# A change to a kernel

A Trainium2 kernel in raw Bass. Each change is traced through the code before it is run; then its result is given, and at the end why.

## The inputs

From the reference program:

~~~python
D_MODEL = 1024
BATCH = 1
SEQ = 256
DEPTH = 1
DEC_BATCH = 1
DEC_SEQ = 512
PAST_LEN = 128
HEAD_DIM = 64
N_ATTN_HEADS = 8
ATTN_WIDTH = N_ATTN_HEADS * HEAD_DIM
HYENA_WIDTH = D_MODEL - ATTN_WIDTH
HYENA_ORDER = 2
SHORT_CONV = 3
FILTER_EMB = 33
FILTER_BANDS = (FILTER_EMB - 1) // 2
FILTER_HIDDEN = 64
FAST_DECAY_PCT = 0.3
SLOW_DECAY_PCT = 1.5
DECAY_TARGET = 1e-2
DILATED_PATTERNS = ((128, 1), (512, 4), (2048, 16))
N_EXPERTS = 16
EC_CAPACITY = 2
D_EXPERT = 2816
NORM_EPS = 1e-6
MASK_VALUE = -1e30
IN_WIDTH = 3 * ATTN_WIDTH + 3 * HYENA_WIDTH
kernel_name = 'hymba_longnet_hyena_ec_encoder'
_drawn_inputs = setup_inputs
def setup_inputs(seed: int = 0) -> dict:
    key = jax.random.key(seed)
    ks = jax.random.split(key, 24)
    nrm = lambda k, shape, scale: jax.random.normal(k, shape, jnp.float32) * scale
    gain = lambda k, shape: 1.0 + 0.02 * jax.random.normal(k, shape, jnp.float32)
    return {
        'x_prompt': nrm(ks[0], (BATCH, SEQ, D_MODEL), 1.0),
        'x_sample': nrm(ks[1], (DEC_BATCH, DEC_SEQ, D_MODEL), 1.0),
        'norm_mix_g': gain(ks[2], (DEPTH, D_MODEL)),
        'w_in': nrm(ks[3], (DEPTH, D_MODEL, IN_WIDTH), D_MODEL ** -0.5),
        'short_w': nrm(ks[4], (DEPTH, SHORT_CONV, 3 * HYENA_WIDTH), SHORT_CONV ** -0.5),
        'short_b': nrm(ks[5], (DEPTH, 3 * HYENA_WIDTH), 0.02),
        'filt_w1': nrm(ks[6], (DEPTH, FILTER_EMB, FILTER_HIDDEN), FILTER_EMB ** -0.5),
        'filt_b1': nrm(ks[7], (DEPTH, FILTER_HIDDEN), 0.1),
        'filt_w2': nrm(ks[8], (DEPTH, FILTER_HIDDEN, FILTER_HIDDEN), FILTER_HIDDEN ** -0.5),
        'filt_b2': nrm(ks[9], (DEPTH, FILTER_HIDDEN), 0.1),
        'filt_w3': nrm(ks[10], (DEPTH, FILTER_HIDDEN, FILTER_HIDDEN), FILTER_HIDDEN ** -0.5),
        'filt_b3': nrm(ks[11], (DEPTH, FILTER_HIDDEN), 0.1),
        'filt_w4': nrm(ks[12], (DEPTH, FILTER_HIDDEN, HYENA_ORDER * 2 * HYENA_WIDTH), 0.1 * FILTER_HIDDEN ** -0.5),
        'filt_freq': gain(ks[13], (DEPTH, FILTER_HIDDEN)),
        'hyena_skip': nrm(ks[14], (DEPTH, HYENA_ORDER, HYENA_WIDTH), 1.0),
        'attn_out_g': gain(ks[15], (DEPTH, ATTN_WIDTH)),
        'hyena_out_g': gain(ks[16], (DEPTH, HYENA_WIDTH)),
        'w_out': nrm(ks[17], (DEPTH, D_MODEL, D_MODEL), D_MODEL ** -0.5),
        'norm_ffn_g': gain(ks[18], (DEPTH, D_MODEL)),
        'w_router': nrm(ks[19], (DEPTH, D_MODEL, N_EXPERTS), D_MODEL ** -0.5),
        'w_gate': nrm(ks[20], (DEPTH, N_EXPERTS, D_MODEL, D_EXPERT), D_MODEL ** -0.5),
        'w_up': nrm(ks[21], (DEPTH, N_EXPERTS, D_MODEL, D_EXPERT), D_MODEL ** -0.5),
        'w_down': nrm(ks[22], (DEPTH, N_EXPERTS, D_EXPERT, D_MODEL), D_EXPERT ** -0.5),
        'final_g': gain(ks[23], (D_MODEL,)),
    }
def setup_inputs(seed=0):
    import zlib
    import numpy as np
    out = dict(_drawn_inputs(seed))
    spreads = {}
    factors = {'filt_freq': 6.315,
     'attn_out_g': 4.315,
     'hyena_out_g': 4.484,
     'norm_ffn_g': 4.434,
     'final_g': 2.902}
    for name, (base, spread) in spreads.items():
        noise = np.random.default_rng([zlib.crc32(name.encode()), seed]).standard_normal(out[name].shape)
        drawn = base * np.exp(spread * noise) if base else spread * noise
        out[name] = jnp.asarray(drawn.astype(out[name].dtype))
    for name, factor in factors.items():
        out[name] = (out[name] * factor).astype(out[name].dtype)
    return out
~~~

## The kernel

This version passes the check below. Parts that the changes do not touch are left out, as marked.

~~~python
import math
from contextlib import ExitStack
import numpy as np
import concourse.bass as bass
from concourse import mybir
F32 = mybir.dt.float32
F32R = mybir.dt.float32r
BF16 = mybir.dt.bfloat16
U32 = mybir.dt.uint32
ALU = mybir.AluOpType
ACT = mybir.ActivationFunctionType
AX = mybir.AxisListType
P = 128
D = 1024
KD = D // P
W = 512
HEADS, DH = 8, 64
L_PROMPT, L_SAMPLE = 256, 512
TOKENS = L_PROMPT + L_SAMPLE
TILES = TOKENS // P
FIRST_TILE = (0, L_PROMPT // P)
# ... lines 22 to 25 left out
FILTER_EMB, FILTER_HID, ORDER = 33, 64, 2
# ... lines 27 to 35 left out
UNIT_W = D * CW // P
# ... lines 37 to 51 left out
def group_of(tile):
    return 0 if tile < FIRST_TILE[1] else 1
def encoder(nc, t, out_prompt, out_sample):
    xn_dram = nc.dram_tensor("xn_rows", [TOKENS, D], F32).ap()
    y_dram = nc.dram_tensor("y_rows", [TOKENS, D], F32).ap()
    with ExitStack() as ctx:
        def sem(name):
            return ctx.enter_context(nc.semaphore(name))
# ... lines 60 to 76 left out
        ident = sb("ident", [P, P])
        gbc = sb("gbc", [P, D])
# ... lines 79 to 96 left out
        x = view(xreg, 0, (TILES, D))
        hT = view(hreg, 0, (KD, TOKENS))
        wbuf = [view(wreg, 16 * s, (KD, W)) for s in range(2)]
        attn = view(areg, 0, (TILES, W))
        hrow = [view(areg, 4 * s, (D,)) for s in range(2)]
        uv = view(vreg, 0, (TILES, W))
        qT = view(breg, 0, (4, TOKENS))
        kT = view(breg, 12, (4, TOKENS))
        vrow = view(breg, 24, (TILES, W))
        bias = view(breg, 36, (HEADS, BIAS_W))
        s_sb = [view(breg, 64 + 2 * s, (W,)) for s in range(2)]
        p_sb = [view(breg, 68 + 2 * s, (W,)) for s in range(2)]
        pT = [view(breg, 72 + 2 * s, (4, P)) for s in range(2)]
        feats = view(breg, 64, (TOKENS,), FILTER_EMB)
        mlp_y = view(breg, 67, (TOKENS,), FILTER_HID)
        mlp_k = view(breg, 70, (TOKENS,), FILTER_HID)
        mlp_w = view(breg, 73, (3, FILTER_HID), FILTER_HID)
        mlp_b = view(breg, 74, (4,), FILTER_HID)
        junk1 = view(breg, 76, (D,))
        hid = view(breg, 92, (TOKENS,), FILTER_HID)
        x12 = view(breg, 0, (2, TILES, W))
        fwd = [view(breg, 24, (4, 2, L_PROMPT // 2)), view(breg, 28, (4, 4, L_SAMPLE // 2))]
        inv = [view(breg, 44, (2, 1, L_PROMPT)), view(breg, 46, (2, 2, L_SAMPLE))]
        sink = view(breg, 62, (W,))
        decay = view(breg, 64, (TILES, W))
        kf = [view(breg, 54, (4, 1, W)), view(breg, 76, (4, 2, W))]
# ... lines 123 to 125 left out
        ab = [view(hreg, 16, (2, 2, W)), view(hreg, 0, (2, 4, W))]
        ysum = [view(hreg, 16, (4, 1, W)), view(hreg, 0, (4, 2, W))]
        odd_sums = view(xreg, 16, (2, 2, W))
        uspec = view(wreg, 8, (4, W))
        w4 = view(wreg, 0, (2, ORDER, W), FILTER_HID)
        w4b_skip = view(gbc, 0, (ORDER, W), FILTER_HID + 1)
# ... lines 132 to 134 left out
        def by_rows(unit, kind):
            return unit.rearrange("p (k c) -> p k c", c=(D if kind == "d" else CW))
        xg = view(xreg, 0, (D,), SLOTS)
        ysc = view(xreg, 4, (D,), SLOTS)
# ... lines 139 to 154 left out
        idx_scatter = view(xreg, 22.5, (1,), SLOTS).bitcast(U32)
        gate_now = view(xreg, 22.75, (1,), SLOTS)
        yfin = view(hreg, 0, (TILES, D))
        bank = [ctx.enter_context(nc.psum_tensor(f"bank{i}", [P, 512], F32)) for i in range(8)]
# ... lines 159 to 165 stand in the diff
        ssq_done, msq_done, root_done = sem("ssq_done"), sem("msq_done"), sem("root_done")
        mlp_mm, mlp_pre, mlp_sin = sem("mlp_mm"), sem("mlp_pre"), sem("mlp_sin")
        h_row, h_turned, h_act, h_dve = (sem(n) for n in ("h_row", "h_turned", "h_evac_act", "h_evac_dve"))
        qk_mm, qk_act, qk_dve = sem("qk_mm"), sem("qk_evac_act"), sem("qk_evac_dve")
        v_mm, v_act, v_dve = sem("v_mm"), sem("v_evac_act"), sem("v_evac_dve")
        score_mm, biased, exp_done = sem("score_mm"), sem("biased"), sem("exp_done")
        pt_mm, pt_done, pv_mm, attn_row = sem("pt_mm"), sem("pt_done"), sem("pv_mm"), sem("attn_row")
        u_mm, u_act, u_dve, pads = sem("u_mm"), sem("u_raw_act"), sem("u_raw_dve"), sem("pads")
        conv_mid, conv_done, u_turned = sem("conv_mid"), sem("conv_done"), sem("u_turned")
        ut_act, ut_dve = sem("u_row_act"), sem("u_row_dve")
        w4_done = sem("w4_done")
        job_mm, job_odd, job_read, y_done = sem("job_mm"), sem("job_odd_sums"), sem("job_read"), sem("y_done")
        attn_normed, attn_turned, mix_act = sem("attn_normed"), sem("attn_turned"), sem("mix_evac_act")
        hy_normed, hy_turned, mix_dve = sem("hy_normed"), sem("hy_turned"), sem("mix_evac_dve")
        out_mm, res_done, y_init = sem("out_mm"), sem("residual_done"), sem("y_init")
        xn_row, xn_turned, xn_act, xn_dve, xn_out = (sem(n) for n in ("xn_row", "xn_turned", "xn_evac_act", "xn_evac_dve", "xn_out"))
        logit_mm, logit_off, logit_exp, aff_done = (sem(n) for n in ("logit_mm", "logit_off", "logit_exp", "aff_done"))
        affT_mm, chosen, chosen_mm, chosen_done = (sem(n) for n in ("affT_mm", "chosen", "chosen_mm", "chosen_done"))
        raw_in = [sem(f"raw_in{s}") for s in range(RAW_RING)]
        hi_done, lo_done, unit_mm = sem("hi_done"), sem("lo_done"), sem("unit_mm")
        pool_step, gathered, scattered, gate_set = (sem(n) for n in ("pool_step", "gathered", "scattered", "gate_set"))
        xe_mm, xe_hi, xe_done = sem("xe_mm"), sem("xe_hi"), sem("xe_done")
        silu_done, h_done, h_turned2 = sem("silu_done"), sem("h_done"), sem("expert_h_turned")
        hs_hi, hs_done, ysc_done = sem("hs_hi"), sem("hs_done"), sem("ysc_done")
        yfin_in = [sem(f"yfin_in{i}") for i in range(TILES)]
        fin_row, out_done = sem("fin_row"), sem("out_done")
        N_X, N_MIX, N_HY, N_FFN, N_FIN = 0, 6, 12, 18, 24
# ... lines 193 to 197 left out
        LAST_A = JOBS.index(("A", 3, 1)) + 1
        def through(kind, q):
            return max(n + 1 for n, job in enumerate(JOBS) if job[:2] == (kind, q))
        def half_tiles(q):
            return GROUP_LEN[HY[q][0]] // P // 2
        def ys_before(q):
# ... lines 204 to 209 stand in the diff
            return tok0, GROUP_LEN[g], BIAS_OFF - (tile - FIRST_TILE[g]) * P
        def every_second(buf, col0, tile):
            start = col0 + (tile - tile % 2) * P + tile % 2
# ... lines 213 to 215 left out
        def _(sp):
            def load_x(i):
                g = group_of(i)
# ... lines 219 to 238 stand in the diff
                sp.dma_start(convw[:, n, :], t["short_w"][0, n].rearrange("(c p) -> p c", p=P),
                             allow_slow_non_contiguous=True).then_inc(consts_in, 16)
            sp.dma_start(convw[:, 3, :], t["short_b"][0].rearrange("(c p) -> p c", p=P),
                         allow_slow_non_contiguous=True).then_inc(consts_in, 16)
            sp.dma_start(wrt[:, :, :], t["w_router"][0].rearrange("(k p) e -> p k e", p=P)).then_inc(consts_in, 16)
            sp.wait_ge(qk_mm, 4)
            load_chunk(2)
            sp.wait_ge(qk_mm, 8)
            load_chunk(3)
            sp.wait_ge(v_mm, TILES)
            load_chunk(4)
# ... lines 250 to 260 left out
            sp.dma_start(w4b_skip[0:FILTER_HID], w4_src[:, :, 1, :]).then_inc(w4_in, 16)
            sp.dma_start(w4b_skip[FILTER_HID:FILTER_HID + 1], t["hyena_skip"]).then_inc(w4_in, 16)
            sp.wait_ge(u_mm, 4)
            load_chunk(5)
            sp.wait_ge(u_mm, 8)
            sp.dma_start(w4[:, 0], w4_src[:, :, 0, :]).then_inc(w4_in, 16)
            w_out = t["w_out"][0].rearrange("(k p) n -> p k n", p=P)
            sp.wait_ge(u_mm, 12)
            sp.dma_start(wbuf[1], w_out[:, :, 0:W]).then_inc(w_in_sem[1], 16)
            sp.wait_ge(job_mm, LAST_A)
            sp.dma_start(gbc[:, 0:W], t["attn_out_g"][0].partition_broadcast(P)).then_inc(gain_in, 16)
            sp.dma_start(gbc[:, W:D], t["hyena_out_g"][0].partition_broadcast(P)).then_inc(gain_in, 16)
            sp.wait_ge(job_read, through("U", 3))
            for i in range(TILES - 2, TILES):
                load_x(i)
            sp.wait_ge(y_done, ys_before(4))
            sp.dma_start(wbuf[0], w_out[:, :, W:D]).then_inc(w_in_sem[0], 16)
# ... lines 278 to 287 left out
            for n in range(RAW_RING):
                if n == 7:
                    sp.wait_ge(ssq_done, N_FFN)
# ... lines 291 to 293 left out
            sp.dma_start(gbc[:, :], t["norm_ffn_g"][0].partition_broadcast(P)).then_inc(gain_in, 16)
            for i in range(TILES):
# ... lines 296 to 298 left out
                sp.dma_start(xn_dram[i * P:(i + 1) * P, 0:W], attn[:, i, :]).then_inc(xn_out, 16)
                sp.dma_start(xn_dram[i * P:(i + 1) * P, W:D], uv[:, i, :]).then_inc(xn_out, 16)
            sp.dma_start(gbc[:, :], t["final_g"].partition_broadcast(P)).then_inc(gain_in, 16)
# ... lines 302 to 312 left out
            for i in range(TILES):
                g = group_of(i)
                dst = (out_prompt, out_sample)[g][0, (i - FIRST_TILE[g]) * P:(i - FIRST_TILE[g] + 1) * P, :]
# ... lines 316 to 321 left out
        def _(pe):
            def filter_layer(n):
                if n == 0:
                    pe.wait_ge(mlp_in, 16 * 8)
                else:
                    pe.wait_ge(mlp_sin, n)
                for g in range(2):
                    lo, n_pos = FIRST_TILE[g] * P, GROUP_LEN[g]
                    lhsT = mlp_w[0:FILTER_EMB, 0, :] if n == 0 else mlp_w[:, n, :]
                    rhs = (feats if n == 0 else hid)[:, lo:lo + n_pos]
                    mm = pe.matmul(bank[6 + g][0:FILTER_HID, 0:n_pos], lhsT, rhs, start=True, stop=True)
                mm.then_inc(mlp_mm, 1)
            def turn(rows, b, turned):
                for half in range(2):
# ... lines 336 to 350 stand in the diff
                b = 2 * (r % 2)
                for k in range(KD):
                    lhsT = wbuf[c % 2][:, k, m * P:(m + 1) * P]
                    pe.matmul(bank[b][:, 0:L_SAMPLE], lhsT, hT[:, k, L_PROMPT:TOKENS],
                              start=(k == 0), stop=(k == KD - 1))
                    mm = pe.matmul(bank[b + 1][:, 0:L_PROMPT], lhsT, hT[:, k, 0:L_PROMPT],
                                   start=(k == 0), stop=(k == KD - 1))
                mm.then_inc(done, 1)
            pe.wait_ge(h_act, TILES)
            pe.wait_ge(h_dve, TILES)
            for c in range(2):
                pe.wait_ge(w_in_sem[c], 16)
# ... lines 363 to 370 stand in the diff
                    pe.wait_ge(v_act if i % 2 == 0 else v_dve, i // 2)
                for k in range(KD):
                    mm = pe.matmul(bank[4 + i % 2][:, :], hT[:, k, i * P:(i + 1) * P], wbuf[0][:, k, :],
# ... lines 374 to 383 left out
            def turn_probs(u):
# ... lines 385 to 388 left out
                for j in range(n_keys // P):
                    mm = pe.transpose(cols(2 + u % 2, 4, P)[:, j, :], p_sb[u % 2][:, j * P:(j + 1) * P], ident[:, :])
# ... lines 391 to 413 left out
            def turn_u(r):
                pe.wait_ge(conv_done, r + 1)
                if r >= 2:
                    pe.wait_ge(ut_act, r - 1)
                    pe.wait_ge(ut_dve, r - 1)
                for i in range(TILES):
                    mm = pe.transpose(cols(4 + 2 * (r % 2) + i // 3, 4, P)[:, i % 3, :],
                                      every_second(uc[r % 2], 2 * group_of(i), i), ident[:, :])
                    if i % 3 == 2:
                        mm.then_inc(u_turned, 1)
# ... lines 424 to 426 left out
            for r in range(NU):
                c = 3 + r // 4
                if r % 4 == 0:
                    pe.wait_ge(w_in_sem[c % 2], 16 * (c // 2 + 1))
# ... lines 431 to 447 stand in the diff
                    for odd in range(2):
                        h_cols = every_second(hid, 0, tile0 + 2 * at_tile + odd)
                        zero_lag = at_tile == 0 and odd == 0
                        pe.matmul(bank[b + 2 * odd][:, :], h_cols, w4[:, 0, o, :], start=True, stop=not zero_lag)
                        if zero_lag:
                            pe.matmul(bank[b][:, :], zsel[0:FILTER_HID + 1, g, :], w4b_skip[:, o, :],
                                      start=False, stop=True)
                        mm = pe.matmul(bank[b + 2 * odd + 1][:, :], h_cols, w4[:, 1, o, :], start=True, stop=True)
# ... lines 456 to 478 left out
            def turn_four(src, b):
                for k in range(4):
                    mm = pe.transpose(cols(b, 4, P)[:, k, :], src[:, k * P:(k + 1) * P], ident[:, :])
# ... lines 482 to 492 left out
            def project_out(i):
                pe.wait_ge(mix_act, i + 1)
                pe.wait_ge(mix_dve, (i | 1) + 1)
                for half in range(2):
                    if i >= 1:
                        pe.wait_ge(res_done, 2 * i - 1 + half)
                    for k in range(KD):
                        mm = pe.matmul(bank[4 + half][:, :], hT[:, k, i * P:(i + 1) * P], wbuf[1 - half][:, k, :],
                                       start=(k == 0), stop=(k == KD - 1))
                    mm.then_inc(out_mm, 1)
            def turn_xn(i):
                pe.wait_ge(xn_row, 2 * (i + 1))
                if i >= 1:
                    pe.wait_ge(xn_act, i)
# ... lines 507 to 512 stand in the diff
                    mm = pe.matmul(bank[6][:, i * EXPERTS:(i + 1) * EXPERTS], hT[:, k, i * P:(i + 1) * P],
                                   wrt[:, k, :], start=(k == 0), stop=(k == KD - 1))
                mm.then_inc(logit_mm, 1)
# ... lines 516 to 519 left out
            pe.wait_ge(w_in_sem[1], 64)
            pe.wait_ge(w_in_sem[0], 64)
# ... lines 522 to 534 left out
            for i in range(TILES):
                b, col = (1, i * P) if i < FIRST_TILE[1] else (0, (i - FIRST_TILE[1]) * P)
                mm = pe.matmul(bank[b][0:EXPERTS, col:col + P], aff[:, i, :], ident[:, :], start=True, stop=True)
            mm.then_inc(affT_mm, 1)
            pe.wait_ge(chosen, 1)
            pe.matmul(bank[2][0:SLOTS, 0:EXPERTS], idxf, ident[0:EXPERTS, 0:EXPERTS], start=True, stop=True)
            pe.matmul(bank[3][0:SLOTS, 0:EXPERTS], vals, ident[0:EXPERTS, 0:EXPERTS],
                      start=True, stop=True).then_inc(chosen_mm, 1)
            def turn_in():
                for half in range(2):
                    for k in range(4):
                        mm = pe.transpose(cols(6 + half, 4, SLOTS)[:, k, :],
                                          xg[:, (4 * half + k) * P:(4 * half + k + 1) * P], ident[0:SLOTS, 0:SLOTS])
# ... lines 548 to 552 left out
            def multiply(n, kind, c, count):
                w_hi, w_lo = (by_rows(sp_unit[n % SPLIT_RING][part], kind) for part in range(2))
                pe.wait_ge(lo_done, count + 1)
                if kind == "d":
                    for j in range(CHUNK):
                        for half in range(2):
                            mm = three_passes(bank[4 + half][0:SLOTS, :], hsT[0][:, j, :], hsT[1][:, j, :],
                                              w_hi[:, j, half * W:(half + 1) * W], w_lo[:, j, half * W:(half + 1) * W],
                                              c == 0 and j == 0, c == CHUNKS - 1 and j == CHUNK - 1)
                else:
                    out = bank["gu".index(kind)][0:SLOTS, 0:CW]
# ... lines 564 to 567 left out
            def turn_hidden(done):
                pe.wait_ge(h_done, done + 1)
                for j in range(CHUNK):
                    mm = pe.transpose(cols(2, CHUNK, SLOTS)[:, j, :], h_now[:, j * P:(j + 1) * P],
                                      ident[0:SLOTS, 0:SLOTS])
# ... lines 573 to 607 left out
        def _(act):
            def square_sum(src, col, junk):
                if col >= 1:
                    act.wait_ge(ssq_done, col)
                act.activation(junk, src, ACT.Square, accum_out=ssq[:, col:col + 1]).then_inc(ssq_done, 1)
            def take_root(n, c0, count):
                act.wait_ge(msq_done, n)
                act.activation(root[:, c0:c0 + count], msq[:, c0:c0 + count], ACT.Sqrt).then_inc(root_done, 1)
# ... lines 616 to 633 stand in the diff
                               scale=(-(DH ** -0.5) if r < 4 else 1.0)).then_inc(qk_act, 1)
            for i in range(0, TILES, 2):
                act.wait_ge(v_mm, i + 1)
                act.copy(vrow[:, i, :], bank[4][:, :]).then_inc(v_act, 1)
# ... lines 638 to 644 left out
                               accum_out=den[:, u:u + 1]).then_inc(exp_done, 1)
            def rows_of_u(r):
                act.wait_ge(u_turned, 2 * r + 1)
                part, m = divmod(r, 4)
# ... lines 649 to 655 stand in the diff
                    act.wait_ge(conv_done, r - 1)
                act.copy(uraw[r % 2][:, L_PROMPT + 3:TOKENS + 3], bank[2 * (r % 2)][:, 0:L_SAMPLE]).then_inc(u_act, 1)
                if r >= 1:
                    rows_of_u(r - 1)
                act.wait_ge(u_act, r + 1)
                act.wait_ge(u_dve, r + 1)
                if r >= 2:
                    act.wait_ge(u_turned, 2 * (r - 1))
                act.activation(uc[r % 2], uraw[r % 2][:, 1:TOKENS + 3], ACT.Identity,
                               bias=convw[:, 3, r:r + 1], scale=convw[:, 1, r:r + 1]).then_inc(conv_mid, 1)
            rows_of_u(NU - 1)
            def mix_columns(i):
                act.wait_ge(attn_turned, i + 1)
                act.copy(hT[:, 0:4, i * P:(i + 1) * P], cols(0, 4, P)).then_inc(mix_act, 1)
            act.wait_ge(conv_done, NU)
            act.wait_ge(h_dve, TILES)
            for n, (kind, q, _) in enumerate(JOBS):
                if kind in "KU":
                    act.wait_ge(job_mm, n + 1)
                    for part in range(2):
                        ins = act.copy(odd_sums[:, n % 2, part, :], bank[4 * (n % 2) + 2 * part + 1][:, :])
                    ins.then_inc(job_odd, 1)
                if n == JOBS.index(("U", 0, 0)):
                    for i in range(TILES):
                        square_sum(attn[:, i, :], N_MIX + i, sink)
                if n == JOBS.index(("I", 2, 0)):
# ... lines 682 to 695 stand in the diff
            for i in range(TILES):
                if i + 2 < TILES:
# ... lines 698 to 704 stand in the diff
            act.wait_ge(logit_off, 1)
            act.activation(aff, aff, ACT.Exp).then_inc(logit_exp, 1)
            def hi_part(n, e):
                slot, turns = n % RAW_RING, n // RAW_RING
# ... lines 709 to 713 left out
                act.copy(sp_unit[n % SPLIT_RING][0], raw[slot]).then_inc(hi_done, 1)
            def tokens_hi(count):
                for half in range(2):
                    act.wait_ge(xe_mm, count * 2 + 1 + half)
                    act.copy(xeT[0][:, 4 * half:4 * half + 4, :], cols(6 + half, 4, SLOTS)).then_inc(xe_hi, 1)
            def hidden_hi(count):
                act.wait_ge(h_turned2, count)
                act.copy(hsT[0], cols(2, CHUNK, SLOTS)).then_inc(hs_hi, 1)
            def expert(e, last=False):
                for c in range(CHUNKS):
# ... lines 724 to 735 left out
                    if c == CHUNKS - 1:
                        act.wait_ge(unit_mm, e * UNITS_PER_EXPERT + (n + 3 if more else n + 1))
                        act.wait_ge(gate_set, e + 1)
                        act.activation(ysc[:, 0:W], bank[4][0:SLOTS, :], ACT.Copy,
# ... lines 740 to 756 left out
            expert(EXPERTS - 1, last=True)
            act.wait_ge(scattered, 16 * EXPERTS)
            act.wait_ge(gathered, 16 * (EXPERTS + 1))
# ... lines 760 to 766 stand in the diff
            def step(ins):
                steps[0] += 1
                ins.then_inc(dve_step, 1)
                dve.wait_ge(dve_step, steps[0])
            def filter_arguments(n):
                dve.wait_ge(mlp_mm, n + 1)
                if n == 0:
                    dve.wait_ge(mlp_in, 16 * 8)
                else:
                    dve.wait_ge(mlp_sin, n)
                for g in range(2):
                    lo, n_pos = FIRST_TILE[g] * P, GROUP_LEN[g]
                    ins = dve.tensor_scalar(mlp_y[:, lo:lo + n_pos], bank[6 + g][0:FILTER_HID, 0:n_pos],
                                            mlp_b[:, n:n + 1], mlp_b[:, 3:4], ALU.add, ALU.mult)
                step(ins)
                step(dve.tensor_scalar(mlp_k, mlp_y, 1.0 / (2.0 * math.pi), ROUND_MAGIC, ALU.mult, ALU.add))
                step(dve.tensor_scalar(mlp_k, mlp_k, ROUND_MAGIC, None, ALU.subtract))
                step(dve.scalar_tensor_tensor(mlp_y, mlp_k, -TWO_PI_HI, mlp_y, ALU.mult, ALU.add))
                step(dve.scalar_tensor_tensor(mlp_y, mlp_k, -TWO_PI_LO, mlp_y, ALU.mult, ALU.add))
                dve.tensor_scalar(mlp_y, mlp_y, PI_IN, -PI_IN, ALU.min, ALU.max).then_inc(mlp_pre, 1)
            def mean_square(c0, count, width, n_sums):
                dve.wait_ge(ssq_done, n_sums)
                dve.tensor_scalar(msq[:, c0:c0 + count], ssq[:, c0:c0 + count], 1.0 / width, EPS,
                                  ALU.mult, ALU.add).then_inc(msq_done, 1)
            def inverse_root(n, c0, count):
                dve.wait_ge(root_done, n)
# ... lines 793 to 815 stand in the diff
                                  -(DH ** -0.5) if r < 4 else 1.0, None, ALU.mult).then_inc(qk_dve, 1)
            for i in range(1, TILES, 2):
                dve.wait_ge(v_mm, i + 1)
                dve.tensor_copy(vrow[:, i, :], bank[5][:, :]).then_inc(v_dve, 1)
            def bias_scores(u):
# ... lines 821 to 825 left out
                dve.tensor_tensor_reduce(s_sb[u % 2][:, 0:n_keys], bank[u % 2][:, 0:n_keys],
                                         bias[:, head, c0:c0 + n_keys], 1.0, 3e38, ALU.add, ALU.min,
                                         negmax[:, u:u + 1]).then_inc(biased, 1)
            def copy_probs(u):
# ... lines 830 to 834 left out
                dve.tensor_copy(pT[u % 2][:, 0:n, :], cols(2 + u % 2, 4, P)[:, 0:n, :]).then_inc(pt_done, 1)
            def attention_row(tile):
                h0 = tile * HEADS
                dve.wait_ge(exp_done, h0 + HEADS)
                step(dve.reciprocal(rden[:, h0:h0 + HEADS], den[:, h0:h0 + HEADS]))
                dve.wait_ge(pv_mm, h0 + HEADS)
                dve.tensor_tensor(attn[:, tile, :].rearrange("p (h c) -> p h c", h=HEADS),
                                  cols(4 + tile % 2, HEADS, DH),
                                  rden[:, h0:h0 + HEADS].unsqueeze(2).to_broadcast([P, HEADS, DH]),
                                  ALU.mult).then_inc(attn_row, 1)
            dve.wait_ge(bias_in, 16)
# ... lines 846 to 859 left out
            for g in range(2):
                tok0 = FIRST_TILE[g] * P
                dve.tensor_scalar(zsel[0:FILTER_HID, g, 0:1], hid[:, tok0:tok0 + 1], -1.0, None, ALU.mult)
                dve.memset(zsel[FILTER_HID:FILTER_HID + 1, g, 0:1], 1.0)
            def rows_of_u(r):
                dve.wait_ge(u_turned, 2 * r + 2)
                part, m = divmod(r, 4)
                dst = uv if part == 0 else x12[:, part - 1]
                dve.tensor_copy(dst[:, 3:6, m * P:(m + 1) * P],
                                cols(5 + 2 * (r % 2), 4, P)[:, 0:3, :]).then_inc(ut_dve, 1)
            for r in range(NU):
                dve.wait_ge(u_mm, r + 1)
                dve.tensor_copy(uraw[r % 2][:, 1:L_PROMPT + 1],
# ... lines 873 to 887 stand in the diff
                uc_, us, umc, ums = (uspec[:, m, :] for m in range(4))
                first = steps[0]
                def op(dst, a, b_, alu, after=None):
# ... lines 891 to 898 left out
                op(uc_, ce, co, ALU.add)
                op(us, se, so, ALU.add)
                op(umc, se, so, ALU.subtract)
                dve.tensor_tensor(ums, ce, co, ALU.subtract).then_inc(job_read, 1)
# ... lines 903 to 907 left out
                op(y[0], y[0], y[1], ALU.subtract, after=5)
                op(y[2], y[2], y[3], ALU.add, after=7)
# ... lines 910 to 913 left out
                op(uc_, y[1], uc_, ALU.add, after=12)
                op(umc, y[3], umc, ALU.subtract, after=13)
                op(y[1], y[0], y[2], ALU.subtract, after=14)
                op(y[3], uc_, umc, ALU.subtract, after=15)
                op(y[0], y[0], y[2], ALU.add, after=16)
# ... lines 919 to 939 stand in the diff
                if kind == "A":
                    for odd in range(2):
                        for part in range(2):
                            i = 2 * at_tile + odd
                            ins = dve.tensor_tensor(ab[g][:, part, i, :], bank[b + 2 * odd + part][:, :],
                                                    decay[:, tile0 + i, :], ALU.mult)
                    ins.then_inc(job_read, 1)
                if kind == "K":
                    for part in range(2):
                        even, odd = bank[b + 2 * part][:, :], odd_sums[:, n % 2, part, :]
                        dve.tensor_tensor(kf[g][:, part, at_tile, :], even, odd, ALU.add)
                        first, second = (even, odd) if part == 0 else (odd, even)
                        ins = dve.tensor_tensor(kf[g][:, 2 + part, at_tile, :], first, second, ALU.subtract)
# ... lines 953 to 956 left out
                if kind == "I":
                    for i in range(2 * half_tiles(q)):
                        ins = dve.tensor_tensor(uv[:, tile0 + i, :], bank[b + i][:, :], x12[:, o, tile0 + i, :],
                                                ALU.mult)
                    ins.then_inc(job_read, 1)
            def mix_columns(i):
                dve.wait_ge(hy_turned, i + 1)
                dst = hT[:, 4:8, (i - i % 2) * P:(i - i % 2 + 2) * P].rearrange("p k (c o) -> p k c o", o=2)
                dve.tensor_copy(dst[:, :, :, i % 2], cols(1, 4, P)).then_inc(mix_dve, 1)
# ... lines 966 to 972 stand in the diff
                dve.wait_ge(xn_turned, 2 * i + 2)
                dve.tensor_copy(hT[:, 4:8, i * P:(i + 1) * P], cols(3, 4, P)).then_inc(xn_dve, 1)
            for i in range(TILES):
                if i + 2 < TILES:
                    mix_columns(i + 2)
                if i >= TILES - 2:
                    dve.wait_ge(x_in[i], 32)
                for half in range(2):
                    dve.wait_ge(out_mm, 2 * i + half + 1)
                    dve.tensor_tensor(x[:, i, half * W:(half + 1) * W], x[:, i, half * W:(half + 1) * W],
                                      bank[4 + half][:, :], ALU.add).then_inc(res_done, 1)
# ... lines 984 to 990 stand in the diff
                normed(uv[:, i, :], x[:, i, W:D], N_FFN + i, gbc[:, W:D], xn_row)
            xn_columns(TILES - 1)
            dve.wait_ge(logit_mm, TILES)
            dve.wait_ge(y_init, 16 * TILES)
            logit = cols(6, TILES, EXPERTS)
            step(dve.tensor_reduce(lmax, logit, AX.X, ALU.max))
            dve.tensor_tensor(aff, logit, lmax.unsqueeze(2).to_broadcast([P, TILES, EXPERTS]),
                              ALU.subtract).then_inc(logit_off, 1)
            dve.wait_ge(logit_exp, 1)
            step(dve.tensor_reduce(lsum, aff, AX.X, ALU.add))
            step(dve.reciprocal(lmax, lsum))
# ... lines 1002 to 1005 left out
            step(dve.tensor_copy(affT[:, L_SAMPLE:TOKENS], bank[1][0:EXPERTS, 0:L_PROMPT]))
            for lo, hi, slot0, cap in ((0, L_SAMPLE, 0, CAP_SAMPLE), (L_SAMPLE, TOKENS, CAP_SAMPLE, CAP_PROMPT)):
                for n in range(slot0, slot0 + cap, 8):
                    step(dve.max(vals[:, n:n + 8], affT[:, lo:hi]))
                    step(dve.max_index(idxu[:, n:n + 8], vals[:, n:n + 8], affT[:, lo:hi]))
                    if n + 8 < slot0 + cap:
                        step(dve.match_replace(affT[:, lo:hi], vals[:, n:n + 8], affT[:, lo:hi], -1.0))
            dve.tensor_copy(idxf[:, CAP_SAMPLE:SLOTS], idxu[:, CAP_SAMPLE:SLOTS])
            dve.tensor_scalar(idxf[:, 0:CAP_SAMPLE], idxu[:, 0:CAP_SAMPLE], float(L_PROMPT), None,
                              ALU.add).then_inc(chosen, 1)
# ... lines 1016 to 1019 left out
            def lo_part(n, e):
                dve.wait_ge(hi_done, e * UNITS_PER_EXPERT + (n + 1))
                s = n % SPLIT_RING
                dve.tensor_tensor(sp_unit[s][1], raw[n % RAW_RING], sp_unit[s][0].bitcast(F32),
                                  ALU.subtract).then_inc(lo_done, 1)
            def hidden():
                dve.tensor_tensor(h_now, bank[1][0:SLOTS, 0:CW], silu, ALU.mult).then_inc(h_done, 1)
            def tokens_lo(count):
                dve.wait_ge(xe_hi, count * 2)
                for half in range(2):
                    ks = slice(4 * half, 4 * half + 4)
                    ins = dve.tensor_tensor(xeT[1][:, ks, :], cols(6 + half, 4, SLOTS), xeT[0][:, ks, :].bitcast(F32),
                                            ALU.subtract)
                ins.then_inc(xe_done, 1)
            def hidden_lo(count):
                dve.wait_ge(hs_hi, count)
                dve.tensor_tensor(hsT[1], cols(2, CHUNK, SLOTS), hsT[0].bitcast(F32),
                                  ALU.subtract).then_inc(hs_done, 1)
            def expert(e, last=False):
                for c in range(CHUNKS):
# ... lines 1040 to 1052 left out
                    if c == CHUNKS - 1:
                        dve.wait_ge(unit_mm, e * UNITS_PER_EXPERT + (n + 3 if more else n + 1))
                        dve.wait_ge(gate_set, e + 1)
                        dve.tensor_scalar(ysc[:, W:D], bank[5][0:SLOTS, :], gate_now, None,
# ... lines 1057 to 1067 left out
            hidden_lo(1)
            with dve.Fori(0, EXPERTS - 1) as e:
                expert(e)
            expert(EXPERTS - 1, last=True)
# ... lines 1072 to 1078 stand in the diff
            last_row = pool.to_reg(TOKENS - 1)
            def gather(index_set, count):
                pool.wait_ge(xn_out, 32 * TILES)
                pool.wait_ge(index_set, count)
# ... lines 1083 to 1087 left out
            with pool.Fori(0, EXPERTS) as e:
# ... lines 1089 to 1096 left out
                pool.indirect_dma_start(y_dram, bass.IndirectOffsetOnAxis(ap=idx_scatter, axis=0), ysc, None,
                                        bounds_check=last_row, compute_op=ALU.add).then_inc(scattered, 16)
                pool.wait_ge(scattered, e * 16 + 16)
            pool.wait_ge(gathered, 16 * (EXPERTS + 1))
def shape_tables():
    f32 = np.float32
    tables = {"ident": np.eye(P, dtype=f32)}
# ... lines 1104 to 1113 left out
    deltas = np.linspace(math.log(1e-2) / 0.3, math.log(1e-2) / 1.5, W, dtype=f32)
# ... lines 1115 to 1130 left out
_INS = ['x_prompt', 'x_sample', 'norm_mix_g', 'w_in', 'short_w', 'short_b', 'filt_w1', 'filt_b1', 'filt_w2',
        'filt_b2', 'filt_w3', 'filt_b3', 'filt_w4', 'filt_freq', 'hyena_skip', 'attn_out_g', 'hyena_out_g',
        'w_out', 'norm_ffn_g', 'w_router', 'w_gate', 'w_up', 'w_down', 'final_g']
def kernel(**inputs):
# ... lines 1135 to 1141 left out
    outs = [nc.dram_tensor(f"out_{n}", (1, length, D), F32, kind="ExternalOutput").ap()
# ... lines 1143 to 1146 left out
~~~

## The check

Each version is built for the chip and then run in the instruction-level simulator with its race detector on. The run must end, and the outputs must be finite and agree with the reference within bounds. A version can fail by a data race, a semaphore race, a deadlock, NaN or inf, wrong values, a read of memory that it has not written, or a refusal by the build. The simulator fills memory that was never written with NaN and refuses most reads of bytes that still belong to an earlier tile.

## Change 1, to the kernel above

~~~diff
--- before.py
+++ after.py
@@ -159,7 +159,8 @@
         def cols(b, n, w, parts=P):
             return bank[b][0:parts, 0:n * w].rearrange("p (n w) -> p n w", n=n)
         x_in = [sem(f"x_in{i}") for i in range(TILES)]
-        consts_in, mlp_in, bias_in, gain_in = (sem(n) for n in ("consts_in", "mlp_in", "bias_in", "gain_in"))
+        ident_in, consts_in, mlp_in, bias_in, gain_in = (
+            sem(n) for n in ("ident_in", "consts_in", "mlp_in", "bias_in", "gain_in"))
         w_in_sem = [sem(f"wbuf_in{s}") for s in range(2)]
         hy_in, w4_in = sem("hyena_tables_in"), sem("w4_in")
         act_step, dve_step = sem("act_step"), sem("dve_step")
@@ -204,6 +205,7 @@
             return sum(half_tiles(p) for p in range(q))
         UNITS = TILES * HEADS
         NU = 12
+        FILTER_AFTER = (1, 3, 5)
         def attn_cols(tile):
             g = group_of(tile)
             tok0 = FIRST_TILE[g] * P
@@ -219,20 +221,21 @@
                 src = (t["x_prompt"], t["x_sample"])[g][0, (i - FIRST_TILE[g]) * P:(i - FIRST_TILE[g] + 1) * P, :]
                 sp.dma_start(x[:, i, :], src).then_inc(x_in[i], 16)
             load_x(0)
-            sp.dma_start(ident[:, :], t["ident"]).then_inc(consts_in, 16)
+            sp.dma_start(ident[:, :], t["ident"]).then_inc(ident_in, 16)
+            for i in range(1, TILES):
+                load_x(i)
+                if i == 1:
+                    sp.dma_start(gbc[:, :], t["norm_mix_g"][0].partition_broadcast(P)).then_inc(gain_in, 16)
+            w_in = t["w_in"][0].rearrange("(k p) n -> p k n", p=P)
+            def load_chunk(n):
+                sp.dma_start(wbuf[n % 2], w_in[:, :, n * W:(n + 1) * W]).then_inc(w_in_sem[n % 2], 16)
+            load_chunk(0)
             sp.dma_start(feats, t["features"]).then_inc(mlp_in, 16)
             sp.dma_start(mlp_w[0:FILTER_EMB, 0, :], t["filt_w1"][0]).then_inc(mlp_in, 16)
             sp.dma_start(mlp_w[:, 1, :], t["filt_w2"][0]).then_inc(mlp_in, 16)
             sp.dma_start(mlp_w[:, 2, :], t["filt_w3"][0]).then_inc(mlp_in, 16)
             for n, name in enumerate(("filt_b1", "filt_b2", "filt_b3", "filt_freq")):
                 sp.dma_start(mlp_b[:, n:n + 1], t[name].rearrange("o h -> h o")).then_inc(mlp_in, 16)
-            for i in range(1, TILES):
-                load_x(i)
-            sp.dma_start(gbc[:, :], t["norm_mix_g"][0].partition_broadcast(P)).then_inc(gain_in, 16)
-            w_in = t["w_in"][0].rearrange("(k p) n -> p k n", p=P)
-            def load_chunk(n):
-                sp.dma_start(wbuf[n % 2], w_in[:, :, n * W:(n + 1) * W]).then_inc(w_in_sem[n % 2], 16)
-            load_chunk(0)
             load_chunk(1)
             sp.dma_start(bias, t["attn_bias"].rearrange("p (h c) -> p h c", h=HEADS)).then_inc(bias_in, 16)
             for n in range(3):
@@ -336,15 +339,13 @@
                     for k in range(4):
                         mm = pe.transpose(cols(b + half, 4, P)[:, k, :], rows[half][:, k * P:(k + 1) * P], ident[:, :])
                     mm.then_inc(turned, 1)
-            filter_layer(0)
-            pe.wait_ge(consts_in, 96)
+            pe.wait_ge(ident_in, 16)
             for i in range(TILES):
                 pe.wait_ge(h_row, i + 1)
                 if i >= 2:
                     pe.wait_ge(h_act, i - 1)
                     pe.wait_ge(h_dve, i - 1)
                 turn([hrow[i % 2][:, 0:W], hrow[i % 2][:, W:D]], 2 * (i % 2), h_turned)
-            filter_layer(1)
             def project(c, m, r, done, freed):
                 for ready, count in freed:
                     pe.wait_ge(ready, count)
@@ -363,8 +364,8 @@
                 for m in range(4):
                     r = 4 * c + m
                     project(c, m, r, qk_mm, [(qk_act, r - 1), (qk_dve, r - 1)] if r >= 2 else [])
-                if c == 0:
-                    filter_layer(2)
+                    if r in FILTER_AFTER:
+                        filter_layer(FILTER_AFTER.index(r))
             pe.wait_ge(w_in_sem[0], 32)
             for i in range(TILES):
                 if i >= 2:
@@ -431,17 +432,18 @@
                 project(c, r % 4, r, u_mm, [(u_act, r - 1), (u_dve, r - 1)] if r >= 2 else [])
                 if r >= 1:
                     turn_u(r - 1)
-            turn_u(NU - 1)
             pe.wait_ge(hy_in, 16 * 13)
             pe.wait_ge(w4_in, 48)
             pe.wait_ge(w4_done, 1)
             pe.wait_ge(u_act, NU)
             pe.wait_ge(u_dve, NU)
-            pe.wait_ge(ut_act, NU)
-            pe.wait_ge(ut_dve, NU)
             for n, (kind, q, at_tile) in enumerate(JOBS):
                 g, o = HY[q]
                 halves, tile0, b = half_tiles(q), FIRST_TILE[g], 4 * (n % 2)
+                if n == 1:
+                    turn_u(NU - 1)
+                    pe.wait_ge(ut_act, NU)
+                    pe.wait_ge(ut_dve, NU)
                 if n >= 2:
                     pe.wait_ge(job_read, n - 1)
                 if kind == "A":
@@ -507,6 +509,7 @@
                     pe.wait_ge(xn_dve, i)
                 turn([attn[:, i, :], uv[:, i, :]], 2, xn_turned)
             def logits(i):
+                pe.wait_ge(consts_in, 80)
                 pe.wait_ge(xn_act, i + 1)
                 pe.wait_ge(xn_dve, i + 1)
                 for k in range(KD):
@@ -616,18 +619,18 @@
             def filter_sine(n):
                 act.wait_ge(mlp_pre, n + 1)
                 act.activation(hid, mlp_y, ACT.Sin).then_inc(mlp_sin, 1)
-            filter_sine(0)
-            for i in range(TILES):
-                act.wait_ge(x_in[i], 16)
-                square_sum(x[:, i, :], N_X + i, junk1)
-            take_root(1, N_X, TILES)
+            for i in range(TILES + 1):
+                if i < TILES:
+                    act.wait_ge(x_in[i], 16)
+                    square_sum(x[:, i, :], N_X + i, junk1)
+                if i >= 1:
+                    take_root(i, N_X + i - 1, 1)
             for i in range(TILES):
                 act.wait_ge(h_turned, 2 * i + 1)
                 act.copy(hT[:, 0:4, i * P:(i + 1) * P], cols(2 * (i % 2), 4, P)).then_inc(h_act, 1)
-            filter_sine(1)
             for r in range(8):
-                if r == 4:
-                    filter_sine(2)
+                if r - 1 in FILTER_AFTER:
+                    filter_sine(FILTER_AFTER.index(r - 1))
                 act.wait_ge(qk_mm, r + 1)
                 dst = (qT, kT)[r // 4][:, r % 4, L_PROMPT:TOKENS]
                 act.activation(dst, bank[2 * (r % 2)][:, 0:L_SAMPLE], ACT.Copy,
@@ -649,7 +652,7 @@
                 dst = uv if part == 0 else x12[:, part - 1]
                 act.copy(dst[:, 0:3, m * P:(m + 1) * P], cols(4 + 2 * (r % 2), 4, P)[:, 0:3, :]).then_inc(ut_act, 1)
             act.wait_ge(pads, 1)
-            act.wait_ge(consts_in, 96)
+            act.wait_ge(consts_in, 80)
             for r in range(NU):
                 act.wait_ge(u_mm, r + 1)
                 if r >= 2:
@@ -682,14 +685,14 @@
                     act.wait_ge(job_read, n + 1)
                     for i in range(FIRST_TILE[1]):
                         square_sum(uv[:, i, :], N_HY + i, sink)
-            take_root(2, N_MIX, TILES)
-            take_root(3, N_HY, FIRST_TILE[1])
+            take_root(7, N_MIX, TILES)
+            take_root(8, N_HY, FIRST_TILE[1])
             mix_columns(0)
             mix_columns(1)
             act.wait_ge(job_read, len(JOBS))
             for i in range(FIRST_TILE[1], TILES):
                 square_sum(uv[:, i, :], N_HY + i, sink)
-            take_root(4, N_HY + FIRST_TILE[1], TILES - FIRST_TILE[1])
+            take_root(9, N_HY + FIRST_TILE[1], TILES - FIRST_TILE[1])
             def xn_columns(i):
                 act.wait_ge(xn_turned, 2 * i + 1)
                 act.copy(hT[:, 0:4, i * P:(i + 1) * P], cols(2, 4, P)).then_inc(xn_act, 1)
@@ -698,7 +701,7 @@
                     mix_columns(i + 2)
                 act.wait_ge(res_done, 2 * (i + 1))
                 square_sum(x[:, i, :], N_FFN + i, attn[:, i, :].bitcast(BF16))
-                take_root(5 + i, N_FFN + i, 1)
+                take_root(10 + i, N_FFN + i, 1)
                 if i >= 1:
                     xn_columns(i - 1)
             xn_columns(TILES - 1)
@@ -760,7 +763,7 @@
             for i in range(TILES):
                 act.wait_ge(yfin_in[i], 16)
                 square_sum(yfin[:, i, :], N_FIN + i, xreg[:, 0:W].bitcast(BF16))
-                take_root(11 + i, N_FIN + i, 1)
+                take_root(16 + i, N_FIN + i, 1)
         @block.vector
         def _(dve):
             steps = [0]
@@ -793,23 +796,22 @@
                 step(dve.reciprocal(rinv[:, c0:c0 + count], root[:, c0:c0 + count]))
             def normed(dst, src, col, gain, done):
                 dve.scalar_tensor_tensor(dst, src, rinv[:, col:col + 1], gain, ALU.mult, ALU.mult).then_inc(done, 1)
-            filter_arguments(0)
-            mean_square(N_X, TILES, D, TILES)
-            inverse_root(1, N_X, TILES)
-            dve.wait_ge(gain_in, 16)
             def h_columns(i):
                 dve.wait_ge(h_turned, 2 * i + 2)
                 dve.tensor_copy(hT[:, 4:8, i * P:(i + 1) * P], cols(2 * (i % 2) + 1, 4, P)).then_inc(h_dve, 1)
             for i in range(TILES):
+                mean_square(N_X + i, 1, D, N_X + i + 1)
                 if i >= 2:
                     h_columns(i - 2)
+                inverse_root(i + 1, N_X + i, 1)
+                if i == 0:
+                    dve.wait_ge(gain_in, 16)
                 normed(hrow[i % 2], x[:, i, :], N_X + i, gbc[:, :], h_row)
             h_columns(TILES - 2)
             h_columns(TILES - 1)
-            filter_arguments(1)
             for r in range(8):
-                if r == 4:
-                    filter_arguments(2)
+                if r - 1 in FILTER_AFTER:
+                    filter_arguments(FILTER_AFTER.index(r - 1))
                 dve.wait_ge(qk_mm, r + 1)
                 dst = (qT, kT)[r // 4][:, r % 4, 0:L_PROMPT]
                 dve.tensor_scalar(dst, bank[2 * (r % 2) + 1][:, 0:L_PROMPT],
@@ -873,15 +875,15 @@
                                 bank[2 * (r % 2) + 1][:, 0:L_PROMPT]).then_inc(u_dve, 1)
                 if r >= 1:
                     rows_of_u(r - 1)
+                if r == NU - 1:
+                    dve.wait_ge(w4_in, 48)
+                    step(dve.tensor_tensor(w4[:, 1], w4[:, 0], w4b_skip[0:FILTER_HID], ALU.subtract))
+                    dve.tensor_tensor(w4[:, 0], w4[:, 0], w4b_skip[0:FILTER_HID], ALU.add).then_inc(w4_done, 1)
                 dve.wait_ge(conv_mid, r + 1)
                 step(dve.scalar_tensor_tensor(uc[r % 2], uraw[r % 2][:, 0:TOKENS + 2], convw[:, 0, r:r + 1],
                                               uc[r % 2], ALU.mult, ALU.add))
                 dve.scalar_tensor_tensor(uc[r % 2], uraw[r % 2][:, 2:TOKENS + 4], convw[:, 2, r:r + 1],
                                          uc[r % 2], ALU.mult, ALU.add).then_inc(conv_done, 1)
-            dve.wait_ge(w4_in, 48)
-            step(dve.tensor_tensor(w4[:, 1], w4[:, 0], w4b_skip[0:FILTER_HID], ALU.subtract))
-            dve.tensor_tensor(w4[:, 0], w4[:, 0], w4b_skip[0:FILTER_HID], ALU.add).then_inc(w4_done, 1)
-            rows_of_u(NU - 1)
             def times_filter(g, f, b):
                 kc, ks, kmc, kms = (kf[g][:, m, f, :] for m in range(4))
                 y = [ysum[g][:, m, f, :] for m in range(4)]
@@ -919,21 +921,22 @@
                 dve.wait_ge(dve_step, steps[0])
                 dve.tensor_tensor(y[2], uc_, umc, ALU.add).then_inc(y_done, 1)
             dve.wait_ge(hy_in, 16 * 13)
-            dve.wait_ge(conv_done, NU)
-            dve.wait_ge(u_turned, 2 * NU)
             for n, (kind, q, at_tile) in enumerate(JOBS):
                 g, o = HY[q]
                 tile0, b = FIRST_TILE[g], 4 * (n % 2)
                 if n == len(JOBS) - 1:
                     mean_square(N_MIX, TILES, W, N_HY)
                     mean_square(N_HY, FIRST_TILE[1], W, N_HY + FIRST_TILE[1])
-                    inverse_root(2, N_MIX, TILES)
+                    inverse_root(7, N_MIX, TILES)
                     dve.wait_ge(gain_in, 48)
                     for i in range(TILES):
                         normed(attn[:, i, :], attn[:, i, :], N_MIX + i, gbc[:, 0:W], attn_normed)
-                    inverse_root(3, N_HY, FIRST_TILE[1])
+                    inverse_root(8, N_HY, FIRST_TILE[1])
                     for i in range(FIRST_TILE[1]):
                         normed(uv[:, i, :], uv[:, i, :], N_HY + i, gbc[:, W:D], hy_normed)
+                if n == 1:
+                    rows_of_u(NU - 1)
+                    dve.wait_ge(conv_done, NU)
                 dve.wait_ge(job_mm, n + 1)
                 if kind in "KU":
                     dve.wait_ge(job_odd, sum(job[0] in "KU" for job in JOBS[:n + 1]))
@@ -966,7 +969,7 @@
             mix_columns(0)
             mean_square(N_HY + FIRST_TILE[1], TILES - FIRST_TILE[1], W, N_FFN)
             mix_columns(1)
-            inverse_root(4, N_HY + FIRST_TILE[1], TILES - FIRST_TILE[1])
+            inverse_root(9, N_HY + FIRST_TILE[1], TILES - FIRST_TILE[1])
             for i in range(FIRST_TILE[1], TILES):
                 normed(uv[:, i, :], uv[:, i, :], N_HY + i, gbc[:, W:D], hy_normed)
             def xn_columns(i):
@@ -984,7 +987,7 @@
                 if i >= 1:
                     xn_columns(i - 1)
                 mean_square(N_FFN + i, 1, D, N_FFN + i + 1)
-                inverse_root(5 + i, N_FFN + i, 1)
+                inverse_root(10 + i, N_FFN + i, 1)
                 if i == 0:
                     dve.wait_ge(gain_in, 64)
                 normed(attn[:, i, :], x[:, i, 0:W], N_FFN + i, gbc[:, 0:W], xn_row)
@@ -1072,7 +1075,7 @@
             dve.wait_ge(gain_in, 80)
             for i in range(TILES):
                 mean_square(N_FIN + i, 1, D, N_FIN + i + 1)
-                inverse_root(11 + i, N_FIN + i, 1)
+                inverse_root(16 + i, N_FIN + i, 1)
                 normed(yfin[:, i, :], yfin[:, i, :], N_FIN + i, gbc[:, :], fin_row)
         @block.gpsimd
         def _(pool):
~~~

### Trace

1. The hunks, in the diff's order.
   - A new semaphore `ident_in` is added beside `consts_in`.
   - `FILTER_AFTER = (1, 3, 5)` is added.
   - SP: `ident` now increments `ident_in`; the x, gain and chunk 0 loads move ahead of the filter loads.
   - PE start: `filter_layer(0)` and `filter_layer(1)` leave the head; the wait becomes `ident_in` 16.
   - PE projection: filter layers run after r = 1, 3, 5 (banks 6, 7).
   - PE Hyena: `turn_u(NU - 1)` and the `ut_act`/`ut_dve` waits move to n == 1.
   - PE logits: a wait on `consts_in` 80.
   - ACT: the first norm becomes a `TILES + 1` loop of `square_sum` and single-column `take_root`; the sines move to r = 2, 4, 6; `consts_in` becomes 80; the root numbers become 7 to 9, 10 + i and 16 + i.
   - DVE: `mean_square` and `inverse_root` go per tile inside the h loop; filter arguments move; the w4 preparation moves into r == NU - 1; `rows_of_u(NU - 1)` moves to n == 1; root numbers are renumbered.

2. `consts_in` total. The remaining increments are three short_w rows, short_b and `wrt`, which is 5 × 16 = 80. Both waits on 80 therefore ask for all of them. DVE reads `convw` only after `conv_mid`, which ACT produces after its own wait. PE reads `ident` after `ident_in` 16, its only increment. Closed.

3. Root numbering. The first norm now issues six roots (1 to 6), then 7, 8, 9, then 10 to 15, then 16 to 21. `msq_done` counts: 6 from the tiles, then two `mean_square` calls on the last job make 8, the next one 9, and the following ones 10 + i. `take_root(7)` is met by the N_MIX call and `take_root(8)` by the N_HY call. The DVE `inverse_root` numbers match. Closed on numbers; the order in which the three engines reach them is a separate question.

4. Filter placement. PE runs layer 0 after r = 1; DVE and ACT run stage 0 at their r = 2, before waiting for `qk_mm` 3. `project(3)` needs `qk_act` 2 and `qk_dve` 2, from r = 0 and 1, which come earlier. Layer 1 after r = 3 needs `mlp_sin` 1, produced at ACT's r = 2. Layer 2 after r = 5 needs `mlp_sin` 2, from ACT's r = 4. Each stage's input is issued earlier on its engine. Banks 6 and 7 are untouched by projections (0 to 3), and layer n's wait on `mlp_sin` n follows DVE's read of those banks through `mlp_pre`. No cycle here.

5. The first norm, ACT side, with TILES = 768 / 128 = 6. The loop runs i = 0 to 6. Trip 0: `square_sum` of column 0. Trip 1: column 1, then `take_root(1, ...)`, which waits `msq_done` 1. Trip 5: column 5, then `take_root(5)`. Trip 6: only `take_root(6)`, with `act.wait_ge(msq_done, n)` at n = 6. The loop `act.copy(hT[:, 0:4, ...]).then_inc(h_act, 1)` stands after all of that. So `h_act` remains 0 until `msq_done` has reached 6.

6. DVE side. Trip 0: `mean_square(N_X, 1, D, 1)` raises `msq_done` to 1; `inverse_root(1)` waits `root_done` 1, which ACT gives on its trip 1; `normed` raises `h_row` to 1. Trip 1: likewise, with `msq_done` 2 and `h_row` 2. Trip 2: `msq_done` 3, then `h_columns(0)` waits `h_turned` 2. PE turns tile 0 on `h_row` 1 and adds two increments, so the wait is met; `h_row` becomes 3. Trip 3: `msq_done` 4, then `h_columns(1)` waits `h_turned` 4; PE's tile 1 needs no `h_act`, so this is met too; `h_row` becomes 4.

7. DVE trip 4. `mean_square(N_X + 4, ...)` waits `ssq_done` 5 and raises `msq_done` to 5. Then `h_columns(2)` executes `dve.wait_ge(h_turned, 2 * i + 2)`, that is 6. Who gives the fifth and sixth increments? PE's `turn` for i = 2, and before it stand `pe.wait_ge(h_act, i - 1)` and `pe.wait_ge(h_dve, i - 1)`, both 1. `h_dve` is already 2. `h_act` is incremented only by the ACT copy loop of step 5.

8. Can ACT reach that copy? It passes `take_root(5)`, since `msq_done` is 5, and on trip 6 waits `msq_done` 6. The sixth increment is DVE's trip 5 `mean_square`, which follows `h_columns(2)` in DVE's program. The engines follow their own streams; the Trainium skill's big-picture page says they synchronize only through semaphores, so nothing lets DVE step past its wait.
   - DVE waits `h_turned` 6, with 4 reached.
   - PE waits `h_act` 1, with 0 reached.
   - ACT waits `msq_done` 6, with 5 reached.
   
   All three are closed on each other. The old code had no such loop: one `take_root(1, N_X, TILES)` followed one `mean_square` over all columns, issued before any `h_columns`.

9. Does anything else raise these counts? `h_act` has no other printed increment than the copies, and the code between ACT's norm loop and copy loop is printed in full. `msq_done` comes only from `mean_square`, and DVE's other calls are later in its program. SP's loads cannot help either: x, gain and ident need no compute wait here. The cycle does not depend on timing.

10. Remaining places, briefly. Moving `turn_u(NU - 1)` to n == 1 puts it between jobs 0 and 1 on PE, with banks 6 and 7 for r = 11; job 0 has base bank 0, job 1 base bank 4, and the `ut` waits stand before job 1. DVE's `rows_of_u(NU - 1)` comes after job 0's read, and ACT's before its jobs, so no hang shows. The w4 preparation writes `w4` after `w4_in` 48 and signals `w4_done`. None of this is reached.

11. Could a race be met before the stop? In the first five tiles each `msq`, `root` and `rinv` column passes through its own semaphore count, `hrow` slot 0 is rewritten only after `h_turned` 2, and slot 1 after 4. Nothing unordered shows there. The fault ranked first is the three-engine wait in the opening norm, certain on every schedule. The forecast is that the run stops at tile 2's transpose.

Verdict before the run: it deadlocks (chance of passing: 2 in 100).

### Result

The version deadlocked.

~~~text
DeadlockException: Deadlock detected!
simulate(): machine quiescent with 28 timeline(s) still parked — deadlock:
  core 0 I-3836: parked on SemWait { wait: SyncWait { sync_type: semaphore, id: 118, ant_name: Some("msq_done"), wait_mode: sem_ge_imm, wait_value: Some(6), wait_reg: None }, receive_overhead_ns: 8 }
  core 0 I-4760: parked on SemWait { wait: SyncWait { sync_type: semaphore, id: 124, ant_name: Some("h_turned"), wait_mode: sem_ge_imm, wait_value: Some(6), wait_reg: None }, receive_overhead_ns: 7 }
[cut]
~~~

## Trying a fix

Steps 5 to 8 found it: the message's first line is ACT parked on `msq_done` 6 at `take_root(6)`, its second DVE parked on `h_turned` 6 in `h_columns(2)`. The rest is cut. ACT must interleave its `h_act` copies with the roots, as DVE interleaves its own.

~~~diff
--- before.py
+++ after.py
@@ -620,4 +620,7 @@
                 act.wait_ge(mlp_pre, n + 1)
                 act.activation(hid, mlp_y, ACT.Sin).then_inc(mlp_sin, 1)
+            def h_columns(i):
+                act.wait_ge(h_turned, 2 * i + 1)
+                act.copy(hT[:, 0:4, i * P:(i + 1) * P], cols(2 * (i % 2), 4, P)).then_inc(h_act, 1)
             for i in range(TILES + 1):
                 if i < TILES:
@@ -626,7 +629,7 @@
                 if i >= 1:
                     take_root(i, N_X + i - 1, 1)
-            for i in range(TILES):
-                act.wait_ge(h_turned, 2 * i + 1)
-                act.copy(hT[:, 0:4, i * P:(i + 1) * P], cols(2 * (i % 2), 4, P)).then_inc(h_act, 1)
+                if i >= 2:
+                    h_columns(i - 2)
+            h_columns(TILES - 1)
             for r in range(8):
                 if r - 1 in FILTER_AFTER:
~~~

ACT's trip 2 copies tile 0 after `take_root(2)`, so `h_act` 1 precedes the wait for `msq_done` 6. Each copy of tile i - 2 needs `h_row` i - 1, whose root was given a trip earlier, and older copies only. Trips 2 to 6 copy tiles 0 to 4 and the last call copies tile 5, so `h_act` still totals 6. The risk is a hidden fault in the moved Hyena work, where several waits and views are left out. Chance of passing: 85 in 100.

The patched version passed the check.

The pass confirms the three-engine cycle of the opening norm and bears out the rest of the change for the simulator; the patched version was not run on a chip. The patch cures the fault. "ACT must interleave" is too strong: DVE could instead issue its sixth `mean_square` before `h_columns(2)`. Given up: from trip 3 on, ACT's square sums and roots stand behind copies waiting on PE's turns.

## Why change 1 failed

A wait can pass only if the increments that its count needs do not themselves depend on that wait; the order in each engine's program is part of that dependence. In the first kernel one `mean_square` over all six columns preceded every `h_columns`.

A chip would hang too: each engine runs its own stream and synchronizes only through semaphores, by the Trainium skill's big-picture page, and the cycle depends on no timing (not run).

The trace in hindsight. Steps 5 to 8 decided it, and they hold. The pass of the patched version, which keeps the filter placement, the `consts_in` 80 waits, the root numbers and the moved `turn_u(NU - 1)`, settles those doubts of steps 2, 3, 4 and 10 for the simulator. Step 10's reading of jobs 0 and 1 leaned on job code that is partly left out.

To carry over. When one handshake over a whole range is split into per-tile handshakes between engines, follow each engine's program order around the loop: a consumer loop left after the handshake loop can hold the buffer release that a later handshake needs.
